# A change to a kernel

A Trainium2 kernel in Tile. Each change is traced through the code before it is run; then its result is given, and at the end why.

## The inputs

From the reference program:

~~~python
D_MODEL = 1024
BATCH = 1
SEQ = 256
DEPTH = 2
CTX_LEN = 256
GRID_W = 64
N_EVEN = (DEPTH + 1) // 2
N_ODD = DEPTH // 2
RMS_EPS = 1e-6
ADA_STD = 0.5 * D_MODEL ** -0.5
A_HEADS = 4
A_DK = 128
A_DV = 128
A_CHUNK = 64
A_WIDTH = A_HEADS * A_DV
B_GROUPS = 4
B_CH = 128
B_CHUNK = 128
B_WIDTH = B_GROUPS * B_CH
MIX_WIDTH = A_WIDTH + B_WIDTH
EVEN_IN = 3 * A_HEADS * A_DK + 2 * A_WIDTH + 2 * B_WIDTH
C_HEADS = 8
C_NOPE = 128
C_ROPE = 64
C_V = 128
C_QRANK = 384
C_KVRANK = 256
C_IN = C_QRANK + C_KVRANK + C_ROPE
Q_BLOCK = 128
ROPE_THETA = 10000.0
ATTN_SCALE = (C_NOPE + C_ROPE) ** -0.5
M_GROUPS = 4
M_PER_GROUP = 8
M_EXPERTS = M_GROUPS * M_PER_GROUP
M_TOPK = 2
M_FF = 512
M_ROWS = 256
kernel_name = 'hybrid_hgrn2_gmlp_mla_hmoe_dit'
_drawn_inputs = setup_inputs
def setup_inputs(seed: int = 0) -> dict:
    key = jax.random.key(seed)
    ks = iter(jax.random.split(key, 32))
    nrm = lambda shape, s: jax.random.normal(next(ks), shape, jnp.float32) * s
    gain = lambda shape: 1.0 + nrm(shape, 0.01)
    D = D_MODEL
    return {
        'x': nrm((BATCH, SEQ, D), 1.0),
        'c': nrm((BATCH, D), 1.0),
        'ctx': nrm((BATCH, CTX_LEN, D), 1.0),
        'c_ctx': nrm((D,), 1.0),
        'ada_w': nrm((DEPTH, D, 6 * D), ADA_STD),
        'ada_b': nrm((DEPTH, 6 * D), 0.01),
        'norm_mix_g': gain((DEPTH, D)),
        'norm_ffn_g': gain((DEPTH, D)),
        'ev_w_in': nrm((N_EVEN, D, EVEN_IN), D ** -0.5),
        'ev_lb_logits': nrm((N_EVEN + 1, A_HEADS * A_DK), 0.1),
        'ev_onorm_g': gain((N_EVEN, A_DV)),
        'ev_sgu_g': gain((N_EVEN, B_WIDTH)),
        'ev_w_s': nrm((N_EVEN, B_GROUPS, B_CHUNK, B_CHUNK), B_CHUNK ** -0.5),
        'ev_b_s': 1.0 + nrm((N_EVEN, B_GROUPS, B_CHUNK), 0.01),
        'ev_w_out': nrm((N_EVEN, MIX_WIDTH, D), MIX_WIDTH ** -0.5),
        'od_w_in': nrm((N_ODD, D, C_IN), D ** -0.5),
        'od_q_norm_g': gain((N_ODD, C_QRANK)),
        'od_w_uq': nrm((N_ODD, C_QRANK, C_HEADS * (C_NOPE + C_ROPE)), C_QRANK ** -0.5),
        'od_kv_norm_g': gain((N_ODD, C_KVRANK)),
        'od_w_ukv': nrm((N_ODD, C_KVRANK, C_HEADS * (C_NOPE + C_V)), C_KVRANK ** -0.5),
        'od_w_out': nrm((N_ODD, C_HEADS * C_V, D), (C_HEADS * C_V) ** -0.5),
        'moe_w_r1': nrm((DEPTH, D, M_GROUPS), D ** -0.5),
        'moe_b_r1': nrm((DEPTH, M_GROUPS), 0.01),
        'moe_w_r2': nrm((DEPTH, M_GROUPS, D, M_PER_GROUP), D ** -0.5),
        'moe_b_r2': nrm((DEPTH, M_GROUPS, M_PER_GROUP), 0.01),
        'moe_w_gu': nrm((DEPTH, M_EXPERTS, D, 2 * M_FF), D ** -0.5),
        'moe_w_dn': nrm((DEPTH, M_EXPERTS, M_FF, D), M_FF ** -0.5),
        'final_g': gain((D,)),
    }
def setup_inputs(seed=0):
    import zlib
    import numpy as np
    out = dict(_drawn_inputs(seed))
    spreads = {}
    factors = {'ctx': 2.858,
     'ada_b': 3.233,
     'norm_mix_g': 6.736,
     'norm_ffn_g': 5.628,
     'ev_lb_logits': 3.142,
     'ev_onorm_g': 8.0,
     'ev_sgu_g': 8.0,
     'ev_b_s': 8.0,
     'od_q_norm_g': 22.312,
     'od_kv_norm_g': 37.821,
     'moe_b_r1': 7.78,
     'moe_b_r2': 8.0,
     'final_g': 38.539}
    for name, (base, spread) in spreads.items():
        noise = np.random.default_rng([zlib.crc32(name.encode()), seed]).standard_normal(out[name].shape)
        drawn = base * np.exp(spread * noise) if base else spread * noise
        out[name] = __import__('jax').numpy.asarray(drawn.astype(out[name].dtype))
    for name, factor in factors.items():
        out[name] = (out[name] * factor).astype(out[name].dtype)
    return out
~~~

## The kernel

This version passes the check below. Parts that the changes do not touch are left out, as marked.

~~~python
from contextlib import ExitStack
import concourse.bass as bass
import concourse.tile as tile
from concourse import mybir
F32 = mybir.dt.float32
BF = mybir.dt.bfloat16
F32R = mybir.dt.float32r
I32 = mybir.dt.int32
AF = mybir.ActivationFunctionType
OP = mybir.AluOpType
AX = mybir.AxisListType
PSUM = bass.MemoryType.PSUM
DRAM = bass.MemoryType.DRAM
D = 1024
EPS = 1e-6
KC = 8
# ... lines 17 to 20 left out
def body(ctx, tc, I, out, dbg=None, stop=None):
    nc = tc.nc
    dbg = dbg or {}
    def open_wxa(l, n):
        wst = ExitStack()
        return wst, [wst.enter_context(tc.tile_pool(name=f"wxa{l}", bufs=n, side="right", reuse_waits="tile"))] * n
    consts = ctx.enter_context(tc.tile_pool(name="consts", bufs=1))
    wpa = ctx.enter_context(tc.tile_pool(name="wpa", bufs=2))
    wpb = ctx.enter_context(tc.tile_pool(name="wpb", bufs=2))
    dram = ctx.enter_context(tc.tile_pool(name="dram", bufs=1, space=DRAM))
    sm = ctx.enter_context(tc.tile_pool(name="sm", bufs=2))
    mm = nc.tensor.matmul
    tp = nc.tensor.transpose
    act = nc.scalar.activation
    V = nc.vector
# ... lines 36 to 39 left out
    xcp = ctx.enter_context(tc.tile_pool(name="xcp", bufs=1, reuse_waits="tile"))
    xx, xctx = consts.tile([128, 2, D], F32, name="xx"), xcp.tile([128, 2, D], F32, name="w")
    xs = [xx[:, 0], xx[:, 1], xctx[:, 0], xctx[:, 1]]
    for t in range(4):
        src = I["x"][0] if t < 2 else I["ctx"][0]
        nc.sync.dma_start(xs[t], src[(t % 2) * 128:(t % 2 + 1) * 128, :])
    iota = consts.tile([128, 128], F32, name="iota")
    nc.gpsimd.iota(iota, pattern=[[1, 128]], base=1, channel_multiplier=0, allow_small_or_imprecise_dtypes=True)
    ident = consts.tile([128, 128], F32, name="ident")
    nc.gpsimd.iota(ident, pattern=[[1, 128]], base=0, channel_multiplier=-1, allow_small_or_imprecise_dtypes=True)
    before = consts.tile([128, 128], BF, name="before")
    V.tensor_scalar(before, ident, 0.0, None, op0=OP.is_gt)
    V.tensor_scalar(ident, ident, 0.0, None, op0=OP.is_equal)
    ones = consts.tile([128, 128], BF, name="ones")
    V.memset(ones, 1.0)
    class Ps:
        def __init__(self, st, name, nacc, nbt, nad=0, ngu=0, ndn=0):
            self.pool = st.enter_context(tc.tile_pool(name=name, bufs=1, space=PSUM, reuse_waits="tile"))
            self.n = {"mm": nacc, "bt": nbt, "ad": nad, "gu": ngu, "dn": ndn}
        def __call__(self, tag, shape=(128, 512)):
            return self.pool.tile(list(shape), F32, name=tag, bufs=self.n[tag])
    def sigmoid_of(e, bound=True):
        if bound:
# ... lines 63 to 69 stand in the diff
        if base is None:
            V.tensor_scalar(v, ss, inv, EPS, op0=OP.mult, op1=OP.add)
        else:
# ... lines 73 to 78 stand in the diff
        V.tensor_tensor(y, y, a, op=OP.mult)
        return y
    def junk_of(n):
        return sm.tile([128, 512], BF, name="junk", bufs=1)[:, 0:n]
    def rstd_of(t, width, inv, junk=None):
        ss = sm.tile([128, 1], F32, name="ss", bufs=4)
        act(junk_of(width) if junk is None else junk, t, AF.Square, accum_out=ss)
        return rsqrt(ss, 1, inv)
    def split(src, H, L, eng=None):
        act(H, src, AF.Copy)
        (eng or V).tensor_tensor(L, src, H, op=OP.subtract)
    def mm3(out, lh, ll, rh, rl, start, stop):
        mm(out, lh, rh, start=start, stop=False, skip_group_check=True)
        mm(out, lh, rl, start=False, stop=False, skip_group_check=True)
        return mm(out, ll, rh, start=False, stop=stop, skip_group_check=True)
    def bcast_row(pool, src, n, name, eng=nc.scalar, **kw):
        t = pool.tile([128, n], F32, name=name, **kw)
        eng.dma_start(t, bass.AP(tensor=src.tensor, offset=src.offset, ap=[[0, 128], [1, n]]))
        return t
    def spread(dst, rows, Q, tag):
        for c in range(2):
            p = Q(tag, (128, 4, 128))
            for j in range(4):
                mm(p[:, j, :], ident[0:8, 4 * c + j, None].to_broadcast([8, 128]), rows, start=True, stop=True)
            act(dst[:, 512 * c:512 * c + 512], p.rearrange("p j n -> p (j n)"), AF.Copy)
    class Router:
        def __init__(self, l, NT, rs, cp, Q, eng=nc.gpsimd):
# ... lines 106 to 124 left out
            self.cm = rs.tile([128, NT, 32], F32, name="cm")
            self.wsel = rs.tile([128, NT, 32], F32, name="wsel")
            self.nb = rs.tile([128, 32], F32, name="nb")
            self.nx = rs.tile([128, 1], I32, name="nx")
            self.Mb = rs.tile([128, NT, 32], BF, name="Mb")
            self.lg = cp.tile([128, NT, 40], F32, name="lg")
            self.v0 = cp.tile([128, NT], F32, name="v0")
        def fold(self, cp):
            C, l = self.NT // 2, self.l
            col = cp.tile([128, C, 2, KC], F32, name="rcol")
            for c in range(C):
                nc.scalar.dma_start(col[:, c], mod[l, 3:5, c].rearrange("g (p k) -> p g k", k=KC))
            one = cp.tile([128, 128], F32, name="one")
            nc.gpsimd.memset(one, 1.0)
            self.wA, self.bS = [], []
            for c in range(C):
                wA = self.cp.tile([128, KC, 40], F32, name=f"wA{c}")
                s1 = cp.tile([128, 40], F32, name="s1")
                bS = self.cp.tile([128, 40], F32, name=f"bS{c}")
                V.tensor_tensor(wA, self.wr, col[:, c, 0, :, None].to_broadcast([128, KC, 40]), op=OP.mult)
                V.tensor_reduce(s1, wA.rearrange("p k e -> p e k"), axis=AX.X, op=OP.add)
                p = self.Q("bt")
                mm(p[:, 0:40], one, s1, start=True, stop=True)
                V.tensor_tensor(bS, p[:, 0:40], self.br, op=OP.add)
                V.tensor_tensor(wA, self.wr, col[:, c, 1, :, None].to_broadcast([128, KC, 40]), op=OP.mult)
                self.wA.append(wA)
                self.bS.append(bS)
        def half(self, t):
            ss = sm.tile([128, 1], F32, name="ss", bufs=4)
# ... lines 154 to 163 stand in the diff
                p = Q("bt", (128, 4, 128))
# ... lines 165 to 175 stand in the diff
                act(hs[:, 0, :], xs[t], AF.Identity, scale=rstd)
                V.scalar_tensor_tensor(hs[:, 1, :], xs[t], rstd, hs[:, 0, :], op0=OP.mult, op1=OP.subtract)
# ... lines 178 to 188 stand in the diff
                return cp.tile([128, NT] + shape, dt, name=f"{name}{t0}")
            def first_hot(x, m, name):
                q = small([5, 8], name)
                e = [128, 5 * NT, 8]
                x, m, qf = x.rearrange("p t g e -> p (t g) e"), m.rearrange("p t g -> p (t g)"), q.rearrange("p t g e -> p (t g) e")
                V.tensor_tensor(qf, x, m[:, :, None].to_broadcast(e), op=OP.is_equal)
                V.scalar_tensor_tensor(qf, qf, -16.0, self.io8[:, None, :].to_broadcast(e), op0=OP.mult, op1=OP.add)
                mn = small([5], name + "m").rearrange("p t g -> p (t g)")
                V.tensor_reduce(mn, qf, axis=AX.X, op=OP.min)
                V.tensor_tensor(qf, qf, mn[:, :, None].to_broadcast(e), op=OP.is_equal)
                return q
            fl = lambda x: x.rearrange("p t g e -> p (t g e)")
            x = lg.rearrange("p t (g e) -> p t g e", g=5)
            m1, m2, l3, hb = small([5], "m1"), small([5], "m2"), small([5, 8], "l3"), small([5, 8], "hb")
            V.tensor_reduce(m1, x, axis=AX.X, op=OP.max)
            h1 = first_hot(x, m1, "h1")
            V.scalar_tensor_tensor(fl(l3), fl(h1), -3.0e38, fl(x), op0=OP.mult, op1=OP.add)
            V.tensor_reduce(m2, l3, axis=AX.X, op=OP.max)
            h2 = first_hot(l3, m2, "h2")
            V.tensor_tensor(fl(hb), fl(h1), fl(h2), op=OP.add)
            Mb = self.Mb
            def chosen(dst, h):
                for i in range(NT):
# ... lines 212 to 246 stand in the diff
                mm(pc[:, 0:32], ones, self.Mb[:, u, :], start=u == 0, stop=u == self.NT - 1)
            nbm = cp.tile([128, 256], F32, name="hh", bufs=2).rearrange("p (e i) -> p e i", i=8)
            V.tensor_copy(nbm, pc[:, 0:32, None].to_broadcast([128, 32, 8]))
            V.tensor_tensor(nbm, nbm, self.thr[:, None, :].to_broadcast([128, 32, 8]), op=OP.is_gt)
            V.tensor_reduce(self.nb, nbm, axis=AX.X, op=OP.add)
            nxf = cp.tile([128, 1], F32, name="nxf")
            V.tensor_reduce(nxf, self.nb, axis=AX.X, op=OP.add)
            V.tensor_copy(self.nx, nxf)
    mark = {}
    def load(src, pool, eng=nc.sync):
        r = []
        for i in range(src.shape[0] // 512):
            w = pool.tile([128, 4, src.shape[1]], F32, name="w")
            mark["load"] = eng.dma_start(w, src[i * 512:(i + 1) * 512, :].rearrange("(k p) n -> p k n", p=128))
            r.append(w)
        return r
    mod = dram.tile([2, 6, 2, D], F32, name="mod")
    def even_layer(HL, main):
        pst = ExitStack()
        P = Ps(pst, "ps0", 4, 3, 1)
        W_in, W_out = I["ev_w_in"][0], I["ev_w_out"][0]
        rs = main.enter_context(tc.tile_pool(name="rs0", bufs=1, reuse_waits="tile"))
        ast = ExitStack()
        ap = ast.enter_context(tc.tile_pool(name="ada", bufs=1))
        with ExitStack() as st:
            ep = st.enter_context(tc.tile_pool(name="early", bufs=1))
            mp = st.enter_context(tc.tile_pool(name="mix0", bufs=1))
# ... lines 274 to 278 left out
            cst = ap.tile([128, KC, 32], F32, name="cst")
# ... lines 280 to 290 left out
            nc.gpsimd.iota(sbi, pattern=[[1, 24], [0, 2]], base=0, channel_multiplier=-1,
# ... lines 292 to 298 left out
            nc.gpsimd.iota(jp, pattern=[[1, 128]], base=0, channel_multiplier=-1, allow_small_or_imprecise_dtypes=True)
# ... lines 300 to 306 left out
            V.memset(gain, 0.0)
            gains = {(1, 1): 0, (0, 4): 1, (1, 4): 2}
            for (l, g), i in gains.items():
                src = I["norm_mix_g" if g == 1 else "norm_ffn_g"][l]
                for j in range(4):
                    nc.gpsimd.dma_start(gain[32 * j:32 * j + 2, i], bass.AP(tensor=src.tensor, offset=src.offset + j * 128,
                                                                            ap=[[0, 2], [512, 2], [1, 128]]))
            def ada_load(l, c, pool):
                return load(I["ada_w"][l][:, c * 512:(c + 1) * 512], pool, nc.gpsimd if l and c >= 12 else nc.sync)
# ... lines 316 to 333 stand in the diff
                    act(r, pa[:, 0:128], AF.Copy)
                for j in range(4):
                    nc.gpsimd.dma_start(mod[l, g, :, half * 512 + j * 128:half * 512 + (j + 1) * 128],
                                        r[32 * j:32 * j + 2, :])
            hH = [HL.tile([128, KC, 256], F32R, name=f"hH{c}") for c in range(2)]
            hL = [HL.tile([128, KC, 256], F32R, name=f"hL{c}") for c in range(2)]
            first, w0 = {}, []
            for hf in range(2):
                for g in range(2):
                    first[2 * g + hf] = ada_load(0, 2 * g + hf, wpb if (hf, g) == (1, 0) else rp)
                w0 += load(W_in[hf * 512:(hf + 1) * 512, 2048:2560], wpa)
            ahead = [w0]
# ... lines 346 to 348 left out
            dg0 = rp.tile([128, D], BF, name="sq", bufs=1)
            for t in range(4):
                V.tensor_scalar(dg[:, t, :], ident, rstd_of(xs[t], D, 1.0 / D, dg0), None, op0=OP.mult)
            for k in range(KC):
# ... lines 353 to 356 left out
                if k % 2:
                    act(raw[k], p, AF.Copy)
# ... lines 359 to 361 left out
            cols = [ep.tile([128, 2, 4, 2], F32, name=f"cols{hf}") for hf in range(2)]
            def first_cols(hf):
# ... lines 364 to 367 left out
                V.scalar_tensor_tensor(cols[hf][:, 1], cols[hf][:, 1], 1.0,
                                       gmix[:, 4 * hf:4 * hf + 4, None].to_broadcast([128, 4, 2]), op0=OP.add, op1=OP.mult)
            def modulated(k):
                if k % 4 == 0:
                    first_cols(k // 4)
                co = cols[k // 4][:, :, k % 4]
                for c in range(2):
# ... lines 375 to 377 left out
                    split(raw[k][:, cs_], hH[c][:, k, :], hL[c][:, k, :])
            def tok(a, k, t):
                return a[t // 2][:, k, (t % 2) * 128:(t % 2 + 1) * 128]
# ... lines 381 to 385 left out
                        nc.sync.dma_start(w[:, :, part, :],
                                          W_in[i * 512:(i + 1) * 512, part * 512 + h * 128:part * 512 + (h + 1) * 128]
                                          .rearrange("(k p) n -> p k n", p=128))
                    r.append(w)
                return r
            todo = [(0, c) for c in range(4, 12)] + [(1, c) for c in range(12)]
            adaq = []
            def ada_ahead(pool=wpb):
                if todo:
# ... lines 395 to 401 stand in the diff
                    ada_next()
                if k == 4 and nxt is not None:
                    ahead.append(nxt())
            def proj(aH, aL, nxt, pre=None):
                w = ahead.pop(0)
                acc = [P("mm") for _ in range(4)]
                for k in range(KC):
                    if pre is not None:
                        pre(k)
                    WH = mp.tile([128, 512], F32R, name="WH", bufs=4)
                    WL = mp.tile([128, 512], F32R, name="WL", bufs=4)
                    split(w[k // 4][:, k % 4, :], WH, WL)
                    for t in range(4):
                        mm3(acc[t], tok(aH, k, t), tok(aL, k, t), WH, WL, k == 0, k == KC - 1)
                    between(k, nxt, pre is not None)
                return acc
            def evac(t, dst, p):
                act(dst, p, AF.Copy) if t % 2 else V.tensor_copy(dst, p)
            ada_ahead()
            acc = proj(hH, hL, lambda: load_head(0, wpa), modulated)
            rst.close()
            gst = ExitStack()
            gp = gst.enter_context(tc.tile_pool(name="gla", bufs=1, side="right", reuse_waits="tile"))
            lb = gp.tile([128, 512], F32, name="lb")
            olb = gp.tile([128, 512], F32, name="olb")
            with tc.issue_after(mark["load"].ins):
# ... lines 428 to 435 left out
                R = Router(0, 4, rs, ap, P, nc.sync)
# ... lines 437 to 465 left out
            H = {}
            def head_proj(h, nxt):
                w = ahead.pop(0)
                acc = [P("mm") for _ in range(4)]
                for k in range(KC):
                    WH = mp.tile([128, 512], F32R, name="WH", bufs=4)
                    WL = mp.tile([128, 512], F32R, name="WL", bufs=4)
# ... lines 473 to 490 left out
            def gla(h):
                qT, f, v = H.pop(h)
                hs = slice(h * 128, (h + 1) * 128)
# ... lines 494 to 502 left out
                qd, kd, kt, S, dec = {}, {}, {}, {}, {}
# ... lines 504 to 540 left out
                for d in range(2):
                    S[d] = gp.tile([128, 7, 128], F32, name=f"S{d}")
# ... lines 543 to 564 left out
                ss = sm.tile([128, 8], F32, name="ssh", bufs=2)
                V.tensor_reduce(ss[:, 0:4], o2, axis=AX.X, op=OP.add)
                rstd = rsqrt(ss[:, 0:4], 4, 1.0 / 128)
# ... lines 568 to 574 left out
                a = vp.tile([128, 512], F32, name="ge", bufs=2)
# ... lines 576 to 581 left out
            cH, cL = [], []
# ... lines 583 to 602 left out
            acc = proj(hH, hL, lambda: load(W_in[:, 2560:3072], wpa))
# ... lines 604 to 606 left out
            for t in range(4):
# ... lines 608 to 613 left out
                rstd = rsqrt(mv[:, 1:2], 1, 1.0)
# ... lines 615 to 621 left out
            acc = proj(hH, hL, lambda: load(W_out[:, 0:512], wpa))
# ... lines 623 to 626 left out
            cH += [HL.tile([128, KC, 256], F32R, name=f"hH{c}") for c in range(2)]
            cL += [HL.tile([128, KC, 256], F32R, name=f"hL{c}") for c in range(2)]
# ... lines 629 to 637 left out
            acc0 = [P("mm") for _ in range(4)]
            for k in range(KC):
                cat_split(k)
                WH = mp.tile([128, 512], F32R, name="WH", bufs=4)
                WL = mp.tile([128, 512], F32R, name="WL", bufs=4)
                split(w[k // 4][:, k % 4, :], WH, WL)
                for t in range(4):
                    mm3(acc0[t], tok(cH, k, t), tok(cL, k, t), WH, WL, k == 0, k == KC - 1)
                if k in (1, 4) and adaq:
                    ada_next()
        with ExitStack() as st:
            cp = st.enter_context(tc.tile_pool(name="out0", bufs=1, reuse_waits="tile"))
            R.cp = R.hp = cp
            R.hn = "h2T"
            def residual(t, half, p):
                hs = slice(half * 512, (half + 1) * 512)
                if t % 2 == 0:
                    g_ = mod[0, 2, t // 2]
                    gates[half] = cp.tile([128, 512], F32, name="gate", bufs=2)
                    nc.scalar.dma_start(gates[half], bass.AP(tensor=g_.tensor, offset=g_.offset + half * 512,
                                                            ap=[[0, 128], [1, 512]]))
                y = cp.tile([128, 512], F32, name="ymix", bufs=2)
                V.tensor_tensor(y, p, gates[half], op=OP.mult)
                (V if half else nc.gpsimd).tensor_tensor(xs[t][:, hs], xs[t][:, hs], y, op=OP.add)
            gates = {}
            R.fold(cp)
# ... lines 664 to 688 stand in the diff
        pst.close()
        return wst, wxa, R
    def moe(R, wxa, nwb, out=None):
        l, NT, cm, wsel, nb, nx, hs = R.l, R.NT, R.cm, R.wsel, R.nb, R.nx, R.hs
        with ExitStack() as st:
            mo = st.enter_context(tc.tile_pool(name=f"moe{l}", bufs=1, reuse_waits="tile"))
            Q = Ps(st, f"psm{l}", 0, 1, 3, 2, 2)
            gate = [bcast_row(mo, mod[l, 5, c], D, f"gt{c}", eng=nc.gpsimd) for c in range(NT // 2)]
            if out is not None:
                fgr = mo.tile([8, 128], F32, name="fgr")
                nc.gpsimd.dma_start(fgr, I["final_g"].rearrange("(k p) -> k p", p=128))
            wxb = st.enter_context(tc.tile_pool(name=f"wxb{l}", bufs=nwb, reuse_waits="tile"))
            n_load = 6 * NE
            if l == 0:
                turn = [wpb] * 2 + [wpa] * 2 + wxa + [wxb] * nwb
                turn = [turn[(i - n_load) % len(turn)] for i in range(len(turn))]
            else:
                turn = [wpb] * 2 + [wpa] * 2 + wxa + [xcp] + [wxb] * nwb
            loads = []
            def load_to(n):
                for i in range(len(loads), min(n, n_load)):
                    p, j = divmod(i, 12)
                    e, j, src = (2 * p + j // 4, j % 4, I["moe_w_gu"]) if j < 8 else (2 * p + (j - 8) // 2, j % 2, I["moe_w_dn"])
                    w = turn[i % len(turn)].tile([128, 2, D], F32, name="w")
# ... lines 713 to 723 left out
            def onehots(places, io, name="P", bufs=1):
                a, n = places.shape[2], io.shape[1]
                P = mo.tile([128, NT, a * n], F32R, name=name, bufs=bufs)
# ... lines 727 to 738 left out
            def gather(P, xT, q0=0, q1=4):
                n = P.shape[2]
                m = 512 // n
                for cb in range(2 * q0 // m, 2 * q1 // m):
                    px = Q("ad", (128, m, n))
                    for j in range(m):
                        k = cb * m + j
                        for i in range(2 * NT):
                            t, part = divmod(i, 2)
                            mm(px[:, j, :], hs[t][:, part, 256 * (k // 2) + k % 2:256 * (k // 2) + 256:2], P[:, t, :],
                               start=i == 0, stop=i == 2 * NT - 1)
                    if R.mod is None:
                        if cb % 2:
                            act(xT[:, cb * m:cb * m + m], px, AF.Copy)
                        else:
                            V.tensor_copy(xT[:, cb * m:cb * m + m], px)
                        continue
                    for j in range(m):
                        k = cb * m + j
                        S, A = [R.mod[:, g, k:k + 1] for g in range(2)]
                        if j % 2:
                            act(xT[:, k], px[:, j], AF.Identity, scale=A, bias=S)
                        else:
                            V.tensor_scalar(xT[:, k], px[:, j], A, S, op0=OP.mult, op1=OP.add)
# ... lines 763 to 817 left out
            def finish(hT, w, PT, ws, fg, z):
                py = [Q("dn") for _ in range(2)]
                o_ = mo.tile([128, 2, D], F32, name="xT", bufs=1)
                o = [o_[:, t] for t in range(2)]
                v0 = mo.tile([128, 2], F32, name="v0")
# ... lines 823 to 834 left out
                for c in range(2):
# ... lines 836 to 842 left out
                    for t in range(2):
                        ss = sm.tile([128, 1], F32, name="ss", bufs=4)
# ... lines 845 to 849 left out
                        rstd = rsqrt(ss, 1, 1.0 / D, v0[:, t:t + 1])
# ... lines 851 to 897 left out
            def overflow(n):
                def small(shape, name, dt=F32):
                    return mo.tile([128] + shape, dt, name=name)
# ... lines 901 to 911 left out
                with tc.For_i(0, n, 1):
# ... lines 913 to 939 left out
                    P = onehots(cme, iota, "y0", 2)
                    xT = mo.tile([128, 8, 128], F32, name="y1", bufs=2)
# ... lines 942 to 950 left out
            def one_hots(g):
                return onehots(cm[:, :, 4 * g:4 * g + 4], iota[:, 0:CAP])
            def rows_tile():
                return mo.tile([128, 8, 256], F32, name="xT", bufs=1)
            def step(p):
                nonlocal xT, P
# ... lines 957 to 961 left out
                Pw = weigh(P, odd, wsel[:, :, 2 * p:2 * p + 2])
                if more:
                    P = one_hots((p + 1) // 2)
                end = p == last and out is not None
                h = [gate_up(xT, b, lambda j: w[j])]
                if end:
                    z = [[None] * 2 for _ in range(2)]
                    for c, t in ((0, 0), (0, 1), (1, 0)):
                        z[t][c] = Q("ad")
                        total(z[t][c], t, c, pend)
                    PT, ws = back(Pw)
                h.append(gate_up(xT, b + CAP, lambda j: w[4 + j]))
                n = 2 * NT
                if more:
                    xT = rows_tile()
                    gather(P, xT, 0, 3)
# ... lines 978 to 985 stand in the diff
                if end:
                    finish(hT, w[8:], PT, ws, fg, z)
                    return
                if more:
                    gather(P, xT, 3, 4)
                else:
                    combine(pend, n - 1, n)
                    pend.clear()
                PT, ws = back(Pw)
                if p < last:
                    gated = p == last - 1 and out is not None
# ... lines 997 to 1006 stand in the diff
                combine(pend)
                pend.clear()
            i = len(loads)
            while turn[i % len(turn)] is not wpa:
                i += 1
            load_to(i)
            n = nc.values_load(nx[0:1, 0:1], min_val=0, max_val=15)
            with tc.If(n > 0):
                overflow(n)
            with tc.manual_schedule(engines=pes):
                for p in range(MID[l] + 1, NP):
                    if p == last and out is not None:
                        fg = mo.tile([128, D], F32, name="y1", bufs=2)
                        spread(fg, fgr, Q, "bt")
                    step(p)
    def odd_layer(HL, main):
        rs = main.enter_context(tc.tile_pool(name="rs1", bufs=1, reuse_waits="tile"))
        with ExitStack() as st:
            lp = st.enter_context(tc.tile_pool(name="mla", bufs=1, reuse_waits="tile"))
            Q = Ps(st, "psa", 4, 4)
            R = Router(1, 2, rs, lp, Q)
            W_in = I["od_w_in"][0]
            wa, wb = load(W_in[:, 0:384], wpa), load(W_in[:, 384:704], wpb)
            cs = lp.tile([128, 2, 2, 128], F32, name="cs")
            nc.gpsimd.dma_start(cs, I["rope"].rearrange("(t p) a n -> p t a n", p=128))
            rows = lp.tile([37, 128], F32, name="mrow")
# ... lines 1033 to 1039 left out
            cols = lp.tile([128, 2, 2, KC], F32, name="mcol")
            V.tensor_copy(cols.rearrange("p g c k -> p (g c k)"), pm[:, 0:32])
            R.mod = rs.tile([128, 2, KC], F32, name="rmod")
# ... lines 1043 to 1050 left out
            def rope(dsts, src, t, nh):
                n = 64 * nh
                fl, halves = lambda x: x.rearrange("p h n -> p (h n)"), lambda x: x.rearrange("p (q b n) -> p q b n", b=2, n=16)
# ... lines 1054 to 1059 left out
            with tc.tile_pool(name="inp", bufs=2, reuse_waits="tile") as ip:
                def normT(p, width, t, dst, g0, low=None):
                    n = width // 128
                    q = ip.tile([128, 384], F32, name="nrm")[:, 0:width]
                    rstd = rstd_of(p, width, 1.0 / width)
# ... lines 1065 to 1123 left out
            with tc.tile_pool(name="att", bufs=1, reuse_waits="tile") as at:
# ... lines 1125 to 1135 left out
                for g in range(4):
# ... lines 1137 to 1164 left out
                    for h in range(2):
# ... lines 1166 to 1179 left out
                        for t in range(2):
# ... lines 1181 to 1188 left out
                            P = at.tile([128, 4, 128], F32, name="P", bufs=2)
# ... lines 1190 to 1203 left out
            with tc.tile_pool(name="rt1", bufs=1, reuse_waits="tile") as R.cp, \
                    tc.tile_pool(name="out1", bufs=1, reuse_waits="tile") as cp:
# ... lines 1206 to 1208 left out
                ws = [load(I["od_w_out"][0][:, half * 512:(half + 1) * 512], (wpa, wpb)[half]) for half in range(2)]
                def residual(t, half, p):
                    hs = slice(half * 512, (half + 1) * 512)
                    y = cp.tile([128, 512], F32, name="ymix", bufs=1)
                    V.tensor_tensor(y, p, gate[:, hs], op=OP.mult)
                    V.tensor_tensor(xs[t][:, hs], xs[t][:, hs], y, op=OP.add)
                acc = [Q("mm") for _ in range(2)]
                for k in range(KC):
                    kn = kp.tile([128, 2, 512], F32R, name="kn")
                    WH, WL = kn[:, 0], kn[:, 1]
                    split(ws[0][k // 4][:, k % 4, :], WH, WL)
                    for t in range(2):
                        tq = slice(t * 128, (t + 1) * 128)
                        mm3(acc[t], oH[:, k, tq], oL[:, k, tq], WH, WL, k == 0, k == KC - 1)
                for t in range(2):
                    residual(t, 0, acc[t])
                    R.half(t)
                WH, WL, rstds = [], [], []
                for t in range(2):
                    tq = slice(t * 128, (t + 1) * 128)
                    acc = Q("mm")
                    for k in range(KC):
                        if t == 0:
                            WH.append(cp.tile([128, 512], F32R, name=f"WH{k}"))
                            WL.append(cp.tile([128, 512], F32R, name=f"WL{k}"))
                            split(ws[1][k // 4][:, k % 4, :], WH[k], WL[k], nc.gpsimd if k % 2 else None)
# ... lines 1235 to 1243 stand in the diff
        wst, wxa, R = even_layer(HL, main)
        if stop != "even":
            moe(R, wxa, 4)
        wst.close()
    if stop:
        return
    wst, wxa = open_wxa(1, 8)
    with ExitStack() as main:
        HL = main.enter_context(tc.tile_pool(name="hl1", bufs=1, side="right", reuse_waits="tile"))
        R = odd_layer(HL, main)
        moe(R, wxa, 4, out)
# ... lines 1255 to 1259 left out
def rope_table():
    import numpy as np
    half, grid_w, seq = 32, 64, 256
    inv = np.float32(10000.0) ** (-np.arange(0, half, 2, dtype=np.float32) / np.float32(half))
    r = np.repeat(np.arange(seq // grid_w, dtype=np.float32), grid_w)
    col = np.tile(np.arange(grid_w, dtype=np.float32), seq // grid_w)
    ang = np.stack([r[:, None] * inv, col[:, None] * inv], axis=1).astype(np.float32)
    cos, sin = np.cos(ang), np.sin(ang)
    one = np.stack([np.stack([cos, cos], axis=2), np.stack([-sin, sin], axis=2)], axis=1).reshape(seq, 2, 64)
    return np.ascontiguousarray(np.concatenate([one, one], axis=2).astype(np.float32))
def kernel(**inputs):
# ... lines 1271 to 1275 left out
    for name in _INS + ["rope"]:
        a = rope_table() if name == "rope" else np.ascontiguousarray(inputs[name])
        arrays[f"in_{name}_dram"] = a
        I[name] = nc.dram_tensor(f"in_{name}_dram", a.shape, mybir.dt.from_np(a.dtype), kind="ExternalInput").ap()
# ... lines 1280 to 1285 left out
~~~

## The check

Each version is built for the chip and then run in the instruction-level simulator with its race detector on. The run must end, and the outputs must be finite and agree with the reference within bounds. A version can fail by a data race, a semaphore race, a deadlock, NaN or inf, wrong values, a read of memory that it has not written, or a refusal by the build. The simulator fills memory that was never written with NaN and refuses most reads of bytes that still belong to an earlier tile. Tile gives a tile its slot at its first write; tiles of one tag take their slots in the order in which the code first writes them, while other ready work may be reordered; a deadlock over slots is found when the kernel is built.

## Change 1, to the kernel above

~~~diff
--- before.py
+++ after.py
@@ -63,7 +63,7 @@
             V.tensor_scalar(e, e, 1.0e19, None, op0=OP.min)
         act(e, e, AF.Ln, bias=1.0)
         act(e, e, AF.Exp, scale=-1.0)
-    def rsqrt(ss, n, inv, base=None):
+    def rsqrt(ss, n, inv, base=None, mid=None):
         v = sm.tile([128, 8], F32, name="rs_v", bufs=4)[:, :n]
         y = sm.tile([128, 8], F32, name="rs_y", bufs=6)[:, :n]
         a = sm.tile([128, 8], F32, name="rs_a", bufs=4)[:, :n]
@@ -73,6 +73,8 @@
             V.scalar_tensor_tensor(v, ss, inv, base, op0=OP.mult, op1=OP.add)
         act(y, v, AF.Ln)
         act(y, y, AF.Exp, scale=-0.5)
+        if mid is not None:
+            mid()
         V.tensor_tensor(a, y, y, op=OP.mult)
         V.tensor_tensor(a, a, v, op=OP.mult)
         V.tensor_scalar(a, a, -0.5, 1.5, op0=OP.mult, op1=OP.add)
@@ -154,10 +156,16 @@
             act(junk_of(512), xs[t][:, 0:512], AF.Square, accum_out=ss)
             V.tensor_scalar(self.v0[:, t:t + 1], ss, 1.0 / D, EPS, op0=OP.mult, op1=OP.add)
         def tile(self, t):
-            cp, Q, c = self.cp, self.Q, t // 2
+            ss = self.square(t)
+            rstd = rsqrt(ss, 1, 1.0 / D, self.v0[:, t:t + 1])
+            self.logits(t, rstd, self.turn(t))
+            return rstd
+        def square(self, t):
             ss = sm.tile([128, 1], F32, name="ss", bufs=4)
             act(junk_of(512), xs[t][:, 512:1024], AF.Square, accum_out=ss)
-            rstd = rsqrt(ss, 1, 1.0 / D, self.v0[:, t:t + 1])
+            return ss
+        def turn(self, t):
+            Q = self.Q
             xT = self.hp.tile([128, KC, 128], F32, name=self.hn, bufs=2)
             xv = xs[t].rearrange("t (p k) -> t k p", k=KC)
             for kk in range(2):
@@ -165,11 +173,12 @@
                 for k in range(4):
                     tp(p[:, k, :], xv[:, kk * 4 + k, :], ident)
                 act(xT[:, kk * 4:kk * 4 + 4, :], p, AF.Copy)
-            pl = Q("bt")
+            return xT
+        def logits(self, t, rstd, xT):
+            c, pl = t // 2, self.Q("bt")
             for k in range(KC):
                 mm(pl[:, 0:40], xT[:, k, :], self.wA[c][:, k, :], start=k == 0, stop=k == KC - 1)
             V.scalar_tensor_tensor(self.lg[:, t, :], pl[:, 0:40], rstd, self.bS[c], op0=OP.mult, op1=OP.add)
-            return rstd
         def rows(self, t, rstd, hs, A=None, S=None):
             self.hs[t] = hs
             if A is None:
@@ -178,11 +187,24 @@
                 return
             h2 = self.cp.tile([128, D], F32, name="h2", bufs=2)
             V.scalar_tensor_tensor(h2, xs[t], rstd, A, op0=OP.mult, op1=OP.mult)
-            nc.gpsimd.tensor_tensor(h2, h2, S, op=OP.add)
+            yield
+            V.tensor_tensor(h2, h2, S, op=OP.add)
             if t == 0:
                 dump(f"h2_{self.l}", h2)
-            split(h2, hs[:, 0, :], hs[:, 1, :])
-        def route(self, t0, t1):
+            yield
+            act(hs[:, 0, :], h2, AF.Copy)
+            yield
+            V.tensor_tensor(hs[:, 1, :], h2, hs[:, 0, :], op=OP.subtract)
+        def place(self, t0, t1):
+            Mb = self.Mb
+            prk = self.Q("bt", (128, 4, 32))
+            for t in range(t0, t1):
+                i = t - t0
+                mm(prk[:, i, :], before, Mb[:, t, :], start=i == 0, stop=t == 0, skip_group_check=True)
+                for u in range(t):
+                    mm(prk[:, i, :], ones, Mb[:, u, :], start=False, stop=u == t - 1, skip_group_check=True)
+            V.scalar_tensor_tensor(self.cm[:, t0:t1], prk[:, 0:t1 - t0, :], 1.0, Mb[:, t0:t1], op0=OP.add, op1=OP.mult)
+        def choose(self, t0, t1):
             NT, cp, Q, lg, l = t1 - t0, self.cp, self.Q, self.lg[:, t0:t1], self.l
             ts = slice(t0, t1)
             def small(shape, name, dt=F32):
@@ -212,35 +234,29 @@
                     V.tensor_tensor(dst[:, i].rearrange("p (g e) -> p g e", g=4), h[:, i, 1:5, :],
                                     h1[:, i, 0, 0:4, None].to_broadcast([128, 4, 8]), op=OP.mult)
             chosen(Mb[:, ts], hb)
-            prk = Q("bt", (128, 4, 32))
-            for i in range(NT):
-                t = t0 + i
-                mm(prk[:, i, :], before, Mb[:, t, :], start=i == 0, stop=t == 0, skip_group_check=True)
-                for u in range(t):
-                    mm(prk[:, i, :], ones, Mb[:, u, :], start=False, stop=u == t - 1, skip_group_check=True)
-            cm = self.cm[:, ts]
-            V.scalar_tensor_tensor(cm, prk[:, 0:NT, :], 1.0, Mb[:, ts], op0=OP.add, op1=OP.mult)
-            ge = small([4], "gex")
-            V.tensor_tensor(ge, lg[:, :, 0:4], m1[:, :, 0:1].to_broadcast([128, NT, 4]), op=OP.subtract)
-            act(ge, ge, AF.Exp)
-            gs, gmax = small([1], "gs"), small([1], "gmax")
-            V.tensor_reduce(gs[:, :, 0], ge, axis=AX.X, op=OP.add)
-            V.tensor_reduce(gmax[:, :, 0], ge, axis=AX.X, op=OP.max)
-            V.reciprocal(gs, gs)
-            V.tensor_tensor(gs, gs, gmax, op=OP.mult)
-            w1, w2, hw = small([5], "w1"), small([5], "w2"), small([5, 8], "l3")
-            V.tensor_tensor(w2, m2, m1, op=OP.subtract)
-            act(w2, w2, AF.Exp)
-            V.tensor_scalar(w1, w2, 1.0, None, op0=OP.add)
-            V.reciprocal(w1, w1)
-            V.tensor_tensor(w1, w1, gs.to_broadcast([128, NT, 5]), op=OP.mult)
-            V.tensor_tensor(w2, w1, w2, op=OP.mult)
-            for h, w in ((hb, w1), (h2, w2)):
-                src = h1 if h is hb else h2
-                V.tensor_tensor(h.rearrange("p t g e -> p (t g) e"), src.rearrange("p t g e -> p (t g) e"),
-                                w.rearrange("p t g -> p (t g)")[:, :, None].to_broadcast([128, NT * 5, 8]), op=OP.mult)
-            V.tensor_tensor(fl(hw), fl(hb), fl(h2), op=OP.add)
-            chosen(self.wsel[:, ts], hw)
+            def rest():
+                ge = small([4], "gex")
+                V.tensor_tensor(ge, lg[:, :, 0:4], m1[:, :, 0:1].to_broadcast([128, NT, 4]), op=OP.subtract)
+                act(ge, ge, AF.Exp)
+                gs, gmax = small([1], "gs"), small([1], "gmax")
+                V.tensor_reduce(gs[:, :, 0], ge, axis=AX.X, op=OP.add)
+                V.tensor_reduce(gmax[:, :, 0], ge, axis=AX.X, op=OP.max)
+                V.reciprocal(gs, gs)
+                V.tensor_tensor(gs, gs, gmax, op=OP.mult)
+                w1, w2, hw = small([5], "w1"), small([5], "w2"), small([5, 8], "l3")
+                V.tensor_tensor(w2, m2, m1, op=OP.subtract)
+                act(w2, w2, AF.Exp)
+                V.tensor_scalar(w1, w2, 1.0, None, op0=OP.add)
+                V.reciprocal(w1, w1)
+                V.tensor_tensor(w1, w1, gs.to_broadcast([128, NT, 5]), op=OP.mult)
+                V.tensor_tensor(w2, w1, w2, op=OP.mult)
+                for h, w in ((hb, w1), (h2, w2)):
+                    src = h1 if h is hb else h2
+                    V.tensor_tensor(h.rearrange("p t g e -> p (t g) e"), src.rearrange("p t g e -> p (t g) e"),
+                                    w.rearrange("p t g -> p (t g)")[:, :, None].to_broadcast([128, NT * 5, 8]), op=OP.mult)
+                V.tensor_tensor(fl(hw), fl(hb), fl(h2), op=OP.add)
+                chosen(self.wsel[:, ts], hw)
+            return rest
         def blocks(self, cp, Q):
             pc = Q("bt")
             for u in range(self.NT):
@@ -316,18 +332,27 @@
             def ada_chunk(l, c, w, cols=None):
                 g, half = divmod(c, 2)
                 pa = P("ad")
+                if cols is None:
+                    return ada_sums(l, c, w, pa)
                 for k in range(KC):
                     for j in range(4):
                         mm(pa[32 * j:32 * j + 32, 0:128], cst[:, k, :], w[k // 4][:, k % 4, j * 128:(j + 1) * 128],
-                           start=k == 0, stop=cols is not None and k == KC - 1, skip_group_check=True)
+                           start=k == 0, stop=k == KC - 1, skip_group_check=True)
                 r = ap.tile([128, 128], F32, name="ada_r", bufs=2)
-                if cols is not None:
-                    act(r, pa[:, 0:128], AF.Copy)
-                    tp(cols[:, c, :], r, ident)
-                    return
+                act(r, pa[:, 0:128], AF.Copy)
+                tp(cols[:, c, :], r, ident)
+            def ada_sums(l, c, w, pa):
+                for k in range(KC):
+                    for j in range(4):
+                        mm(pa[32 * j:32 * j + 32, 0:128], cst[:, k, :], w[k // 4][:, k % 4, j * 128:(j + 1) * 128],
+                           start=k == 0, stop=False, skip_group_check=True)
                 for j in range(4):
                     mm(pa[32 * j:32 * j + 2, 0:128], sbi[:, l * 12 + c, :], adab[:, j * 128:(j + 1) * 128],
                        start=False, stop=True, skip_group_check=True)
+                return l, c, pa
+            def ada_out(l, c, pa):
+                g, half = divmod(c, 2)
+                r = ap.tile([128, 128], F32, name="ada_r", bufs=2)
                 if (l, g) in gains:
                     V.scalar_tensor_tensor(r, pa[:, 0:128], 1.0, gain[:, gains[l, g], half], op0=OP.add, op1=OP.mult)
                 else:
@@ -395,7 +420,7 @@
                     l, c = todo.pop(0)
                     adaq.append((l, c, ada_load(l, c, pool)))
             def ada_next():
-                ada_chunk(*adaq.pop(0))
+                ada_out(*ada_chunk(*adaq.pop(0)))
                 ada_ahead()
             def between(k, nxt, first=False):
                 if k in ((4, 6) if first else (1, 4)) and adaq:
@@ -664,25 +689,69 @@
             ada_ahead(wpa)
             for t in range(4):
                 residual(t, 0, acc0[t])
-            rows, w, WH, WL = {}, ahead[0], [], []
-            for t in range(4):
-                c = t // 2
-                if t % 2 == 0:
-                    rows[c] = (bcast_row(cp, mod[0, 4, c], D, "rA"), bcast_row(cp, mod[0, 3, c], D, "rS"))
-                acc = P("mm")
-                for k in range(KC):
+            w, WH, WL, acc = ahead[0], [], [], {}
+            rA, rS = {}, {}
+            def mod_rows(c):
+                rA[c], rS[c] = (bcast_row(cp, mod[0, i, c], D, n, eng=nc.gpsimd) for i, n in ((4, "rA"), (3, "rS")))
+            def project(t, k0, k1):
+                if k0 == 0:
+                    acc[t] = P("mm")
+                for k in range(k0, k1):
                     if t == 0:
                         WH.append(cp.tile([128, 512], F32R, name=f"WH{k}"))
                         WL.append(cp.tile([128, 512], F32R, name=f"WL{k}"))
                         split(w[k // 4][:, k % 4, :], WH[k], WL[k])
-                    mm3(acc, tok(cH, k, t), tok(cL, k, t), WH[k], WL[k], k == 0, k == KC - 1)
-                R.half(t)
-                residual(t, 1, acc)
-                rstd = R.tile(t)
-                if t == 3:
-                    R.route(0, 3)
-                    R.route(3, 4)
-                R.rows(t, rstd, HL.tile([128, 2, D], F32R, name=("hH0", "hL0", "hH1", "hL1")[t]), *rows[c])
+                    mm3(acc[t], tok(cH, k, t), tok(cL, k, t), WH[k], WL[k], k == 0, k == KC - 1)
+            def rows_of(t):
+                return R.rows(t, rstd[t], HL.tile([128, 2, D], F32R, name=("hH0", "hL0", "hH1", "hL1")[t]), rA[t // 2], rS[t // 2])
+            mod_rows(0)
+            rstd, rows, xT = {}, {}, {}
+            with tc.manual_schedule(engines={mybir.EngineType.PE, mybir.EngineType.DVE, mybir.EngineType.Activation}):
+                project(0, 0, 4)
+                sums = ada_chunk(*adaq.pop(0))
+                project(0, 4, KC)
+                R.half(0)
+                ada_out(*sums)
+                ada_ahead()
+                for t in range(4):
+                    if t < 3:
+                        R.half(t + 1)
+                        project(t + 1, 0, 4)
+                    residual(t, 1, acc[t])
+                    if t:
+                        rows[t - 1] = rows_of(t - 1)
+                        next(rows[t - 1])
+                    ss = R.square(t)
+                    rstd[t] = rsqrt(ss, 1, 1.0 / D, R.v0[:, t:t + 1], (lambda: next(rows[t - 1])) if t else None)
+                    if t == 3:
+                        R.logits(2, rstd[2], xT[2])
+                    xT[t] = R.turn(t)
+                    if t:
+                        next(rows[t - 1])
+                        next(rows[t - 1], None)
+                    if t == 2:
+                        mod_rows(1)
+                    if t < 2:
+                        project(t + 1, 4, KC)
+                        R.logits(t, rstd[t], xT[t])
+                    elif t == 2:
+                        project(3, 4, KC)
+                rows[3] = rows_of(3)
+                next(rows[3])
+                sums = ada_chunk(*adaq.pop(0)) if adaq else None
+                R.logits(3, rstd[3], xT[3])
+                next(rows[3])
+                if sums:
+                    ada_out(*sums)
+                    sums = ada_chunk(*adaq.pop(0)) if adaq else None
+                rest = R.choose(0, 4)
+                next(rows[3])
+                next(rows[3], None)
+                R.place(0, 4)
+                if sums:
+                    ada_out(*sums)
+            print("left", len(adaq), len(todo))
+            rest()
             while adaq:
                 ada_next()
         ast.close()
@@ -978,8 +1047,6 @@
                 elif end:
                     z[1][1] = Q("gu")
                     total(z[1][1], 1, 1, pend)
-                elif p == 0:
-                    gather(P[:, :, 128:256], xT[:, :, 128:256])
                 else:
                     combine(pend, 0, n - 1)
                 hT = turned(h)
@@ -997,10 +1064,11 @@
                     pend.append((down(hT, lambda j: (w[8 + j], w[10 + j]), ws, gated), PT))
                 else:
                     settle(hT, w[8:], PT, ws)
-            P = one_hots(0)
+            with tc.high_priority():
+                P = one_hots(0)
             with tc.manual_schedule(engines=pes):
                 xT = rows_tile()
-                gather(P[:, :, 0:128], xT[:, :, 0:128])
+                gather(P, xT)
                 R.blocks(mo, Q)
                 for p in range(MID[l] + 1):
                     step(p)
@@ -1235,9 +1303,12 @@
                         mm3(acc, oH[:, k, tq], oL[:, k, tq], WH[k], WL[k], k == 0, k == KC - 1)
                     residual(t, 1, acc)
                     rstds.append(R.tile(t))
-                R.route(0, 2)
+                rest = R.choose(0, 2)
+                R.place(0, 2)
+                rest()
                 for t in range(2):
-                    R.rows(t, rstds[t], HL.tile([128, 2, D], F32R, name=f"s{t}"))
+                    for _ in R.rows(t, rstds[t], HL.tile([128, 2, D], F32R, name=f"s{t}")):
+                        pass
         return R
     with ExitStack() as main:
         HL = main.enter_context(tc.tile_pool(name="hl", bufs=1))
~~~

### Trace

1. Hunks, in order.
 - `rsqrt` gains `mid`, called between the ACT `Exp` and the DVE refinement. Tags rs_v, rs_y, rs_a.
 - `Router.tile` is split into `square` (ss, junk), `turn` (h2T, "bt") and `logits` ("bt", lg).
 - `rows` becomes a generator with three yields. The h2 add moves from GpSimd to DVE.
 - `route` becomes `choose`, which returns `rest`, plus `place` (prk in "bt", cm).
 - `ada_chunk` is split into `ada_sums` ("ad") and `ada_out` (ada_r, DMA to `mod`).
 - `ada_next` composes the two.
 - The layer-0 output loop runs inside a manual schedule on PE, DVE and ACT, with `project(t, k0, k1)`, `mod_rows`, and chunks taken from `adaq`.
 - The MoE gathers all of P at once, the `p == 0` branch goes, and `one_hots(0)` gets high priority.
 - The odd layer uses `choose`, `place`, `rest` and exhausts the generators.

2. `rsqrt(..., mid)`: do the extra instructions disturb y or v? `mid` advances `rows[t-1]`, which touches h2 and S, and neither is an rs tile. The lambda reads `t` while that trip is still running, so it names the right row. rs_y has 6 buffers and the block makes four rstds, so holding `rstd[2]` until `R.logits(2, rstd[2], xT[2])` at t=3 leaves no new tile short of a slot.

3. Generator counts for `rows`. For t=1, `next` runs the `scalar_tensor_tensor` into h2, `mid` runs the add, the next call runs the ACT copy into hs, and `next(rows[t - 1], None)` runs the subtract. That is four advances for three yields. `rows[3]` gets four as well: one before the chunk, one after logits, two after `choose`. `self.hs[t] = hs` now runs at the first `next`, which happens for every t. In the odd layer A is None, so the body runs to `return` on the first trip of the `for`. The DVE add has three SBUF operands at partition 0, which is legal.

4. HL slots under the fixed order. `hs` for t=0 takes tag hH0, which holds `cH[0]`, read by `project(0)` and `project(1)`. Can the ACT copy wait on a PE instruction behind it? The copy of row 0 comes at t=1, and `project(t + 1, 4, KC)` for token tile 1 came at the end of t=0. Row 1 (hL0) is written at t=2. Row 2 (hH1) is written at t=3, and `project(3, 4, KC)` closed t=2. Row 3 is later still. No cycle forms. The old and new tiles are 8 KiB each per partition (8·256·4 and 2·1024·4).

5. PSUM. "mm" has 4 slots. `acc[t]` follows `acc0[t]`, whose reader `residual(t, 0, acc0[t])` comes earlier. "bt" has 3 slots; each turn takes two and each logits one, all evacuated in order. h2T has 2 slots: `xT[2]` is read by `logits(2)` just before `R.turn(3)`. "ad" has one slot, and each `ada_out` reads it before the next `ada_chunk` writes. Cross-engine sharing of a bank stays inside a tile that Tile tracks.

6. `rA`/`rS` have one buffer each. `mod_rows(1)` runs at t=2 after `rows[1]` has been exhausted, and `rows_of(2)` reads the new ones at t=3. The mapping 4→rA, 3→rS matches the old one. The old rows are last read by DVE instructions that are already placed, so the GpSimd DMA can pass.

7. `place(0, 4)` writes prk[:, 0..3]. Only i=0 has `start`, and the Trainium skill's PSUM page says such a start clears the bits of the whole bank, so the later columns overwrite first and then accumulate. The four groups use disjoint columns. All Mb rows come from `choose(0, 4)`. The `small` tags carry t0=0 with NT=4, replacing 3+1, so the bytes match. `rest` allocates "l3" again after h2's `first_hot` has read the first one.

8. MoE. `gather(P, xT)` with n=256 gives m=2 and cb 0..3, and px is 512 fp32, one bank. Both halves of xT are written before step 0, so dropping the `p == 0` gather leaves nothing unwritten. Step 0 now calls `combine(pend, 0, n - 1)` on an empty `pend`. Step 0 already reached `combine(pend, n - 1, n)` with the same empty list, because `more` was false there. Its body is left out, so this rests on the empty list being handled alike for either range.

9. The ada queue, where control flow changed most. `todo` starts with 8+12=20 chunks. Who moves them? Only `ada_ahead`, one per call. Old `ada_next` popped one and called `ada_ahead`, so `while adaq: ada_next()` drained `todo` too. The new block calls `ada_chunk(*adaq.pop(0))` three times but `ada_ahead()` only once, after the first. The question is whether `todo` is empty by then.

10. Count the calls before the block. `ada_ahead()` before the first proj gives adaq=1, todo=19. Each `ada_next` keeps adaq=1 and takes one from todo. The first proj does 2 (k=4, 6). The two printed later projs do 2 each. The `acc0` loop does 2 (k in (1, 4)). The four heads, if `head_proj` calls `between` as `proj` does, do 8. The total is 16, leaving adaq=1, todo=3. The `head_proj` tail and the head loop are left out, so the 8 is an inference from `between` taking `nxt`, which `head_proj` also receives.

11. Through the block: `ada_ahead(wpa)` gives adaq=2, todo=2. The first pop and `ada_ahead()` give adaq=2, todo=1. The pop after `next(rows[3])` gives adaq=1. The pop after `if sums:` gives adaq=0, and the last `ada_out` runs. Nothing calls `ada_ahead`. `print("left", len(adaq), len(todo))` would then show 0 and 1, and `while adaq:` does not run. The last chunk is (1, 11).

12. What does (1, 11) write? `divmod(11, 2)` is g=5, half=1, so `mod[1, 5, :, 512:1024]` by four DMAs. No other printed line writes it. Layer 1's MoE reads it in `bcast_row(mo, mod[l, 5, c], D, ...)`, all 1024 columns. Those 512 would be memory never written, and the gate reaches the output. Could an extra chunk in the hidden lines rescue it? One more `ada_next` (17 in all) would make the drain exact, and one more standing entry in `adaq` would make the `while` run. So this failure depends on the count of 16.

13. Could a wait on weights stall the block instead? The first pop takes the chunk queued before the wpa one. A wpa load could at most await the splits of the `acc0` loop, which come before the block and wait for nothing in it. No deadlock follows.

14. Weighing. Slots, generators, banks and gathers close on printed lines. The queue does not: by the printed counts, one chunk stays in `todo` and its half of `mod[1, 5]` is read unwritten. The hidden head lines leave real doubt. The forecast is a read of never-written DRAM in layer 1, with a pass if the unseen lines consume one chunk more.

Verdict before the run: it reads memory that it has not written, or goes out of bounds (chance of passing: 45 in 100).

### Result

The version produced NaN or inf.

~~~text
NonfiniteError: mod_88 has 65536 nan elements, 50%
~~~

## Trying a fix

Steps 11 and 12 found it. A `bcast_row` of `mod` reads 128·1024 elements; 65536 NaN, 50%, is one unwritten 512-column half, likely `mod[1, 5]`. The repair can queue the chunk left in `todo` after the block, once earlier chunks' tiles have been read.

~~~diff
--- before.py
+++ after.py
@@ -753,4 +753,6 @@
             print("left", len(adaq), len(todo))
             rest()
+            if not adaq:
+                ada_ahead()
             while adaq:
                 ada_next()
~~~

With `adaq` empty and one chunk in `todo`, `ada_ahead()` queues (1, 11) and the loop writes its half of `mod`. Its two wpb tiles are requested after all earlier chunks' matmuls are in the code, and `ap` is still open, so no slot cycle is expected. With any other hidden count the loop also drains the queue. The remaining risk is a second fault in the reordered layer or the gathers. Chance of passing: 87 in 100.

The patched version passed the check.

The patched version passed: nothing it read was unwritten, and it met no deadlock over slots. It was not run on a chip. The patch cures the fault. It leaves the last chunk's load and sums outside the manual schedule, as they follow `rest()`; the change had not placed them anywhere. The exact hidden count was not needed. A second refill inside the block, with its own pop, is another place to mend.

## Why change 1 failed

The deciding rule comes from the code: a row must be written before it is read, and a chunk writes its half of `mod` only after `ada_ahead` has moved it from `todo` to `adaq`. Before the change every pop in `ada_next` was followed by that call, so `while adaq` emptied `todo` too. A chip would be harmed as well, since those gate columns would hold whatever the DRAM held before; not run.

The trace in hindsight. The cause was right: steps 9 to 12 decided it, and the unwritten read that was forecast showed up as NaN, because the simulator fills unwritten memory with it. Step 10's eight calls for the heads rested on left-out lines. The failing run supports its total: with two chunks left, (1, 10) would also be missing and the whole row likely NaN, while half of it was. The patched version drains both lists from any backlog, so its pass does not test the count further. Step 8's remark that `more` was false at step 0, and its reading of `combine` on an empty `pend`, also rested on left-out lines; the pass shows only that the check found no harm there.

To carry over. When a helper that pops and refills a queue is split, count pops against refills down to the draining loop, and check that the loop's condition covers the backlog list as well as the queue.
